# A change to a kernel

A Trainium2 kernel in raw Bass. Each change is traced through the code before it is run; then its result is given, and at the end why.

## The inputs

From the reference program:

~~~python
D_MODEL = 1024
BATCH = 1
SEQ = 256
DEPTH = 2
N_MIXERS = 2
N_HGRN_LAYERS = (DEPTH + 1) // 2
N_DSA_LAYERS = DEPTH // 2
HGRN_EXPAND = 128
HGRN_HEADS = D_MODEL // HGRN_EXPAND
HGRN_DK = HGRN_EXPAND
HGRN_DV = D_MODEL // HGRN_HEADS
HGRN_CHUNK = 32
ATT_HEADS = 16
ATT_HEAD_DIM = D_MODEL // ATT_HEADS
ATT_KV_HEADS = 2
ATT_GROUP = ATT_HEADS // ATT_KV_HEADS
IDX_HEADS = 8
IDX_HEAD_DIM = 64
TOPK_MAX = 256
Q_BLOCK = 128
DSA_SPLITS = (ATT_HEADS * ATT_HEAD_DIM, ATT_KV_HEADS * ATT_HEAD_DIM, ATT_KV_HEADS * ATT_HEAD_DIM,
              IDX_HEADS * IDX_HEAD_DIM, IDX_HEAD_DIM, IDX_HEADS)
DSA_IN_WIDTH = sum(DSA_SPLITS)
REL_BUCKETS = 32
REL_MAX_DIST = 128
D_FF = 2816
CONV_WIDTH = 3
EPS = 1e-6
NEG_BIG = -1e30
TINY = 1e-30
N_A_LAYERS = DEPTH // 2
N_B_LAYERS = DEPTH - N_A_LAYERS
CHUNK = 128
GMLP_HALF = 2 * D_MODEL
GMLP_GROUPS = 16
GMLP_GROUP_DIM = GMLP_HALF // GMLP_GROUPS
N_HEADS = 8
QK_NOPE = 128
QK_ROPE = 64
V_DIM = 128
KV_RANK = 256
Q_RANK = 512
def setup_inputs(seed=0):
    out = dict(first_inputs(seed))
    for name, value in second_inputs(seed + 1).items():
        if name != "x":
            out[name + "_2"] = value
    return out
def setup_inputs(seed=0):
    import zlib
    import numpy as np
    out = dict(_drawn_inputs(seed))
    spreads = {}
    factors = {'ffn_conv_b': 2.789,
     'ffn_post_g_2': 3.678,
     'mix_pre_g_2': 2.957,
     'gmlp_ln_g_2': 6.76,
     'gmlp_ln_b_2': 6.932,
     'gmlp_b_s_2': 4.459,
     'kv_norm_g_2': 4.174,
     'kv_a_norm_g_2': 4.549,
     'mla_q_norm_g_2': 8.0}
    for name, (base, spread) in spreads.items():
        noise = np.random.default_rng([zlib.crc32(name.encode()), seed]).standard_normal(out[name].shape)
        drawn = base * np.exp(spread * noise) if base else spread * noise
        out[name] = __import__('jax').numpy.asarray(drawn.astype(out[name].dtype))
    for name, factor in factors.items():
        out[name] = (out[name] * factor).astype(out[name].dtype)
    return out
~~~

## The kernel

This version passes the check below. Parts that the changes do not touch are left out, as marked.

~~~python
from contextlib import ExitStack
import numpy as np
import concourse.bass as bass
from concourse import mybir
ALU = mybir.AluOpType
ACT = mybir.ActivationFunctionType
F32 = mybir.dt.float32
F32R = mybir.dt.float32r
I32 = mybir.dt.int32
AX_X = mybir.AxisListType.X
P = 128
L = 256
TB = L // P
D = 1024
KT = D // P
# ... lines 16 to 30 left out
G2 = 16
BUCKETS, MAX_DIST = 32, 128
# ... lines 33 to 70 left out
def bucket_edges():
    n = np.arange(0, L)
    half = BUCKETS // 2
    large = half + (np.log(np.maximum(n, half) / half) / np.log(MAX_DIST / half) * (BUCKETS - half) + 1e-9).astype(int)
    b = np.where(n < half, n, np.minimum(large, BUCKETS - 1))
    return [int(np.argmax(b == k)) for k in range(BUCKETS)] + [L]
def two_blocks_kernel(nc, T, out):
# ... lines 78 to 92 left out
    def rows(w, r, a=0):
        return [(lambda s: s, w[r * P:(r + 1) * P, a:a + CHUNK])]
# ... lines 95 to 102 left out
    phase("hgrn", [feat(hg_in, D + j * P) for j in range(8)] + [feat(hg_in, j * P) for j in range(8)]
          + [rows(T["hgrn_w_in"][0], k, 2 * D) for k in range(8)] + [feat(hg_in, 3 * D + j * P) for j in range(8)]
          + [rows(T["hgrn_w_out"][0], k) for k in range(8)])
    ffn("ffn0")
    ds_out = T["dsa_w_out"][0]
    phase("dsa", [feat(ds_in, 1792, 72)] + [feat(ds_in, 1280 + j * P) for j in range(4)]
          + [feat(ds_in, D), feat(ds_in, 1152)] + [two(ds_in, j * 64, (j + 8) * 64) for j in range(8)]
# ... lines 110 to 113 left out
    phase("gmlp", [rows(T["gmlp_w_in_2"][0], k, 2048 + hf * D) for hf in range(2) for k in range(8)]
          + [feat(gm_in, j * P) for j in range(16)]
          + [rows(T["gmlp_w_out_2"][0], k) for k in range(16)])
    ffn("ffn3")
    phase("kv", [feat(dkv, 0), feat(dkv, P), twice(dkv, 256)])
    ffn("ffn4")
    phase("mla", [None] * 2 + [feat(dq, j * P) for j in range(4)] + [None] * 8
          + [rows(T["mla_w_o_2"][0], k) for k in range(8)])
# ... lines 122 to 137 left out
    with ExitStack() as ctx:
# ... lines 139 to 152 left out
        H = sb("H", [P, TB, D])
        SQ = sb("SQ", [P, KT, L])
# ... lines 155 to 167 left out
        f_sq = sb("f_sq", [P, 2, 2])
        f_b = sb("f_b", [P, 2])
# ... lines 170 to 183 left out
        ps = ctx.enter_context(nc.psum_tensor("ps", [P, 8, 512], F32))
# ... lines 185 to 195 left out
        Vh, Gh, Fg = cut(8 * K1, 2, D), cut(10 * K1, 8, L), cut(12 * K1, 8, L)
# ... lines 197 to 223 left out
        U, V2 = cut(0, G2, L), cut(4 * K1, 2, 2048)
        WS, WST = cut(8 * K1, G2, P), cut(10 * K1, G2, P)
        lng, lnb = cut(12 * K1, 2048), cut(14 * K1, 2048)
        bsB = cut(8 * K1, G2, P)
        lnsum, lnst = cut(16 * K1, 2, 4), cut(16 * K1 + 16, 2, 8)
        junk = SQ[:, :, :].rearrange("p a b -> p (a b)")
        kn, vm = cut(0, 8, L), cut(2 * K1, 2, D)
# ... lines 231 to 242 left out
        sq_flat = SQ[:, :, :].rearrange("p a b -> p (a b)")
        gain_rows = {"mid": cut(10 * K1, D), "p2": cut(11 * K1, D), "gp": cut(12 * K1, D), "p3": cut(10 * K1, D),
                     "p4": cut(11 * K1, D), "mp": cut(10 * K1, D), "p5": cut(11 * K1, D)}
# ... lines 246 to 248 left out
        used = sem("used")
# ... lines 250 to 253 left out
        def S(name):
            if name not in sems:
                sems[name] = sem(name)
            return sems[name]
# ... lines 258 to 263 left out
        X_TILES = [("hg", 8), ("ffn0", 8), ("ds", 8), ("ffn1", 8), ("ffn2", 8), ("gm", 8), ("ffn3", 8), ("kv", 8),
                   ("ffn4", 8), ("ml", 8), ("mq", 4), ("ffn5", 8)]
        INNER = [("kc", 2), ("mq", 4)]
        TURNS = ["hg", "ffn0", "ds", "ffn1", "ffn2", "gm", "ffn3", "kv", "ml", "ffn5"]
        ROWS = TURNS[1:] + ["out"]
        POST = ["p2", "gp", "p3", "p4", "mp", "p5"]
        GAINS_IN = {"mid": 32, "p2": 32, "gp": 48, "p3": 80, "p4": 80, "mp": 112, "p5": 112}
# ... lines 271 to 273 left out
        NORMED = ["ffn2", "gm", "ffn3", "kv", "ml", "ffn5"]
        SLICED = ["ffn2", "ffn3", "kv", "ffn5"]
        QUARTERS = SLICED + ["gm", "ml"]
# ... lines 277 to 296 left out
        def load(sp, c, srcs, n=0, c0=None):
            c0 = c if c0 is None else c0
# ... lines 299 to 305 left out
        def split_hi(act, c0, n=0):
# ... lines 307 to 313 left out
        def split_lo(dve, c0, n=0):
# ... lines 315 to 322 left out
        def mm3(pe, o, whi, wlo, xhi, xlo, first, last, group=True):
            pe.matmul(o, whi, xhi, start=first, stop=False, skip_group_check=not group)
            pe.matmul(o, wlo, xhi, start=False, stop=False, skip_group_check=not group)
            return pe.matmul(o, whi, xlo, start=False, stop=last, skip_group_check=not group)
        def feat_tile(pe, o, c0, m0=0, K=KT, n=0, x_wait=None, xk=0):
            s = c0 % RING
            whi, wlo = wv(s, K)
            for k in range(K):
                if x_wait is not None:
# ... lines 332 to 336 left out
        def feat_pair(pe, o, c0, x_wait=None):
# ... lines 338 to 344 left out
            if x_wait is not None:
# ... lines 346 to 355 left out
        def tok_rows(pe, banks, c0, k, K, blocks=range(TB)):
            s = c0 % RING
            for tb in blocks:
                for hf in range(2):
                    o = ps[:, banks[2 * tb + hf], :]
                    f = slice(hf * 512, hf * 512 + 512)
                    t = slice(tb * P, tb * P + P)
                    last = mm3(pe, o, x_hi[:, k, t], x_lo[:, k, t], w_hi[:, s, f], w_lo[:, s, f], k == 0, k == K - 1)
            return last
        def tok_rows_hi_first(pe, banks, c0, k, n):
            s = c0 % RING
            parts = [(ps[:, banks[2 * tb + hf], :], slice(tb * P, tb * P + P), slice(hf * 512, hf * 512 + 512)) for tb, hf in BY_ROWS]
# ... lines 368 to 376 left out
        ORDER = {n: BY_HALF if n in ("hgrn", "ffn0") else BY_ROWS for n in ENDS}
        def out_rows(pe, c0, hi, lo, first, last, name, part=(0, 1, 2, 3)):
            s = c0 % RING
            for i in part:
                tb, hf = ORDER[name][i]
                t = slice(tb * P, tb * P + P)
                f = slice(hf * 512, hf * 512 + 512)
                mm = mm3(pe, ps[:, 4 + 2 * tb + hf, :], hi[:, t], lo[:, t], w_hi[:, s, f], w_lo[:, s, f], first, last)
# ... lines 385 to 428 left out
        def row_square(act, tb):
            nc.scalar.activation(sq_flat[:, tb * D:tb * D + D], H[:, tb, :], ACT.Square, accum_out=ss[:, tb:tb + 1])\
# ... lines 431 to 434 left out
        def root_table(act):
            nc.scalar.activation(warm[:, :], eps6[:, :], ACT.Sqrt)
        def act_roots(act, n):
            for tb in range(1 if n in NORMED else 0, TB):
                row_square(act, tb)
            row_root(act, n)
        def row_root(act, n):
            act.wait_ge(*once("row_sq", n, 2, 2))
            nc.scalar.activation(rt[:, :], ss[:, :], ACT.Sqrt, bias=eps6[:, 0:1], scale=1.0 / D).then_inc(S("row_root"), 1)
        def dve_turned(dve, n, gain, part=range(KT)):
            for k in part:
                dve.wait_ge(*x_tiles("x_hi_done", n, k + 1 if n in SLICED else 2 * (k // 2) + 2))
                nc.vector.scalar_tensor_tensor(x_lo[:, k, :], turn_at(n, k), vcol(*gain(k)), x_hi[:, k, :].bitcast(F32),
                                               ALU.mult, ALU.subtract).then_inc(S("x_lo_done"), 1)
        def dve_roots(dve, n):
            dve.wait_ge(*once("row_root", n))
            nc.vector.reciprocal(r_tok[:, :], rt[:, :]).then_inc(S("row_r"), 1)
            dve.wait_ge(*once("row_r", n))
            for tb in range(TB):
                d = nc.vector.tensor_scalar(diag[:, tb, :], c_ident, r_tok[:, tb:tb + 1], None, ALU.mult)
            d.then_inc(S("diag_done"), 1)
        R_BANK = {n: {"gm": 0, "kv": 0}.get(n, 7) for n in TURNS}
        KV_BANK = (6, 7, 1)
        def pe_spread(pe, n):
            pe.wait_ge(*once("diag_done", n))
            for tb in range(TB):
                mm = pe.matmul(ps[:, R_BANK[n], tb * P:tb * P + P], ones[:, 0:P], diag[:, tb, :], start=True, stop=True)
            mm.then_inc(S("spread"), 1)
        def dve_spread(dve, n):
            dve.wait_ge(*once("spread", n))
            nc.vector.tensor_copy(R[:, :], ps[:, R_BANK[n], 0:L]).then_inc(S("r_done"), 1)
            dve.wait_ge(*once("r_done", n))
        def pe_sum(pe, n, o, K, src):
            for j in range(K):
                pe.wait_ge(*inner("sq_act", n, j + 1))
                mm = pe.matmul(o, ones[:, 0:P], src[:, j, :], start=(j == 0), stop=(j == K - 1))
            mm.then_inc(S("sum_done"), 1)
        def act_post(act, n, name, factor=1.0):
            p = POST.index(n)
            for i, (tb, hf) in enumerate(BY_ROWS):
                acc_complete(act, name, i)
                nc.scalar.activation((gs, sl)[hf].rearrange("p a l -> p (a l)"), ps[:, 4 + 2 * tb + hf, :], ACT.Square,
                                     accum_out=f_sq[:, tb, hf:hf + 1]).then_inc(S("f_sq"), 1)
                if hf:
                    act.wait_ge(S("f_sq"), 4 * p + i + 1)
                    act.wait_ge(S("f_b"), 2 * p + tb + 1)
# ... lines 481 to 509 stand in the diff
        def ffn_sp(sp, f):
            c0 = start[FN[f]]
            def g(i, c, cc):
                load(sp, c, [(lambda s: s.rearrange("p (k m) -> p k m", k=KT), gate_src[f][:, :, bass.ds(i * P, P)])], c0=cc)
            def u(i, c, cc):
                load(sp, c, [(lambda s: s.rearrange("p (k m) -> p k m", k=KT), up_src[f][:, :, bass.ds(i * P, P)])], c0=cc)
            def d(i, c, cc):
                load(sp, c, [(lambda s: s, down_src[f][bass.ds(i * P, P), :])], c0=cc)
            def up_down(i, i0, n=0):
                cc = tile_chunk(c0, i0)
                g(i, cc + RING * n, cc)
                u(i, cc + 1 + RING * n, cc + 1)
                if i0 > 1:
                    d(i - 2, cc + 2 + RING * n, cc + 2)
            for i in range(3):
                up_down(i, i)
            with sp.Fori(1, 10) as n:
                up_down(2 * n + 1, 3, n - 1)
                up_down(2 * n + 2, 4, n - 1)
            up_down(21, 21)
            d(20, c0 + 64, c0 + 64)
            d(21, c0 + 65, c0 + 65)
        def ffn_pe(pe, f):
            c0 = start[FN[f]]
            n_ = FN[f]
            conv = f < 2
            def up_part(i, n, i0):
                par = i0 % 2
                c = tile_chunk(c0, i0)
                for what, read in enumerate(("gate_read", "up_read")):
                    pe.wait_ge(lo_done, c + what + 1 + RING * n)
                    if f == 4 and i0 == 0:
                        if what == 0:
                            pe.wait_ge(*once("r_done", "kv"))
                        else:
                            pe.wait_ge(S("kv_rin"), 1)
                    if i0 >= 2:
                        pe.wait_ge(*tile(read, f, i - 1))
                    xw = n_ if i0 == 0 and what == 0 else None
                    if conv:
                        mm = feat_tile(pe, ps[:, 2 * par + what, 0:L], c + what, x_wait=xw)
                    else:
                        mm = feat_pair(pe, ps[:, 2 * par + what, :], c + what, x_wait=xw)
                    mm.then_inc(used, 1)
            def first_tiles():
                LAG = 2
                pe.wait_ge(lo_done, c0 + 2)
                w = [(ps[:, t, :],) + wv((c0 + t) % RING, KT) for t in range(2)]
                for j in range(KT + LAG):
                    if j < KT:
                        pe.wait_ge(*x_tiles("x_hi_done", n_, j + 1))
                        for o, whi, wlo in w:
                            pe.matmul(o[:, 0:L], wlo[:, j, :], x_hi[:, j, :], start=j == 0, stop=False, skip_group_check=True)
                    k = j - LAG
                    if k >= 0:
                        pe.wait_ge(*x_tiles("x_lo_done", n_, k + 1))
                        if k < 4:
                            turn_late(pe, n_, k + 4)
                        for o, whi, wlo in w:
                            mm = pe.matmul(o, whi[:, k, :], x_both[:, k, :, :].rearrange("p a l -> p (a l)"), start=False,
                                           stop=k == KT - 1, skip_group_check=True)
                            if k == KT - 1:
                                mm.then_inc(used, 1)
            def down_part(i, n, i0, c, part=(0, 1, 2, 3)):
                if 0 in part:
                    pe.wait_ge(lo_done, c + 1 + RING * n)
                    pe.wait_ge(*tile("hid_lo", f, i + 1))
                par = i0 % 2
                mm = out_rows(pe, c, h_hi[:, par, :], h_lo[:, par, :], i0 == 0, i0 == NF - 1, n_, part)
                if 3 in part:
                    mm.then_inc(used, 1)
            if f != 4:
                pe_turn(pe, n_)
            if n_ in SLICED:
                first_tiles()
            else:
                up_part(0, 0, 0)
            if f != 4:
                pe_spread(pe, n_)
            up_part(1, 0, 1)
            if f == 4:
                pe_sum(pe, "kc", ps[:, 7, 0:L], 2, rtmp)
            up_part(2, 0, 2)
            if f != 4:
                pe.wait_ge(*once("r_done", n_))
            else:
                pe.wait_ge(S("kc_v"), 1)
            down_part(0, 0, 0, c0 + 6)
            with pe.Fori(1, 10) as n:
                for i0 in (3, 4):
                    up_part(2 * n + i0 - 2, n - 1, i0)
                    down_part(2 * n + i0 - 4, n - 1, i0 - 2, tile_chunk(c0, i0) + 2)
            up_part(21, 0, 21)
            down_part(19, 0, 19, c0 + 63)
            if conv:
# ... lines 605 to 613 stand in the diff
        def ffn_act(act, f):
            c0 = start[FN[f]]
            n_ = FN[f]
            conv = f < 2
            def high(i, par):
                act.wait_ge(*tile("hid", f, i + 1))
                nc.scalar.activation(h_hi[:, par, :], hid[:, par, :], ACT.Copy).then_inc(S("hid_hi"), 1)
            def half(i, n, i0, what, dst, read, done):
                act.wait_ge(used, tile_chunk(c0, i0) + what + 1 + RING * n)
                if i0 > 0:
                    act.wait_ge(*tile(read, f, i))
                nc.scalar.activation(dst[:, :], ps[:, 2 * (i0 % 2) + what, L:2 * L], ACT.Copy).then_inc(S(done), 1)
            def plain_it(i, n, i0):
                par = i0 % 2
                c = tile_chunk(c0, i0) + HI_AHEAD
                split_hi(act, c, n)
                half(i, n, i0, 0, us, "gate_read", "gate_tap")
                split_hi(act, c + 1, n)
                act.wait_ge(*tile("plain_gs", f, i + 1))
                nc.scalar.activation(sl[:, par, :], gs[:, par, :], ACT.Silu).then_inc(S("silu"), 1)
                if i0 > 0:
                    high(i - 1, 1 - par)
                half(i, n, i0, 1, ua, "up_read", "up_tap")
                if i0 > 1:
                    split_hi(act, c + 2, n)
            def it(i, n, i0):
                if not conv:
                    return plain_it(i, n, i0)
                par = i0 % 2
                c = tile_chunk(c0, i0) + HI_AHEAD
                split_hi(act, c, n)
                act.wait_ge(*tile("gate_read", f, i + 1))
                if i0 > 0:
                    act.wait_ge(*tile("silu", f, i))
                nc.scalar.activation(ga[:, :], gs[:, par, :], ACT.Identity, scale=conv_col(2, f, i),
                                     bias=conv_col("b", f, i)).then_inc(S("gate_tap"), 1)
                if i0 > 0:
                    high(i - 1, 1 - par)
                act.wait_ge(*tile("conv_gs", f, i + 1))
                nc.scalar.activation(sl[:, par, :], ga[:, :], ACT.Silu).then_inc(S("silu"), 1)
                split_hi(act, c + 1, n)
                act.wait_ge(*tile("up_read", f, i + 1))
                nc.scalar.activation(ua[:, :], us[:, :], ACT.Identity, scale=conv_col(2, f, NF + i),
                                     bias=conv_col("b", f, NF + i)).then_inc(S("up_tap"), 1)
                if i0 > 1:
                    split_hi(act, c + 2, n)
            if f != 4:
# ... lines 661 to 687 left out
        def conv_dve(dve, f):
            c0 = start[FN[f]]
            def own(k, i, ins=None):
                if ins is not None:
# ... lines 692 to 694 left out
            def tap(src, dst, t, tile):
                return nc.vector.scalar_tensor_tensor(dst[:, t:L], src[:, 0:L - t], conv_col(2 - t, f, tile), dst[:, t:L],
                                                      ALU.mult, ALU.add)
# ... lines 698 to 740 left out
        def plain_dve(dve, f):
            c0 = start[FN[f]]
            def it(i, n, i0):
# ... lines 744 to 748 left out
                nc.vector.tensor_tensor(gs[:, par, :], ps[:, 2 * par, 0:L], us[:, :], ALU.add).then_inc(S("gate_read"), 1)
# ... lines 750 to 759 left out
                nc.vector.tensor_tensor(hid[:, par, :], ps[:, 2 * par + 1, 0:L], ua[:, :], ALU.add).then_inc(S("up_read"), 1)
# ... lines 761 to 763 left out
            for i in range(3):
                it(i, 0, i)
                if f == 4 and i == 1:
                    dve.wait_ge(S("sum_done"), 1)
                    nc.vector.tensor_scalar(RT[:, :], ps[:, 7, 0:L], 1.0 / 256, 1e-6, ALU.mult, ALU.add).then_inc(S("kc_v"), 1)
# ... lines 769 to 801 left out
        def hgrn_pe(pe):
# ... lines 803 to 829 left out
            def score(n, g):
# ... lines 831 to 843 left out
                for hd in range(4 * g, 4 * g + 4):
# ... lines 845 to 847 left out
                    for tb in range(TB):
                        if n < 6:
                            o = (tb * HG + hd) * BLK
                            for j in range(4):
                                t = slice(tb * P + BLK * j, tb * P + BLK * j + BLK)
# ... lines 853 to 929 left out
        def hgrn_act(act):
# ... lines 931 to 945 left out
            def sigmoids(g):
                hd = slice(4 * g, 4 * g + 4)
# ... lines 948 to 973 left out
            for n in range(8):
                split_hi(act, c0 + 16 + n + HI_AHEAD)
                if n == 6:
                    act.wait_ge(S("pd_zero"), 1)
                    act.wait_ge(S("hg_pred"), 6)
                    for j in range(4):
                        t = slice(BLK * j, BLK * j + BLK)
# ... lines 981 to 1013 left out
            def silu(g):
                act.wait_ge(S("hg_g"), 4 * g + 4)
                hd = slice(4 * g, 4 * g + 4)
# ... lines 1017 to 1046 left out
        def rope_angles(dve):
# ... lines 1048 to 1051 left out
            for n, (dst, shift) in enumerate(((us, 0.0), (ua, HALF_PI))):
                linked(dve, nc.vector.tensor_scalar(gs[:, 1, :], gs[:, 0, :], float(1 / (2 * np.pi)), shift / (2 * np.pi),
                                                    ALU.mult, ALU.add))
                linked(dve, nc.vector.tensor_scalar(gs[:, 1, :], gs[:, 1, :], ROUND, None, ALU.add))
                linked(dve, nc.vector.tensor_scalar(gs[:, 1, :], gs[:, 1, :], ROUND, None, ALU.subtract))
                linked(dve, nc.vector.scalar_tensor_tensor(dst[:, :], gs[:, 1, :], -TWO_PI_A, gs[:, 0, :], ALU.mult, ALU.add))
                linked(dve, nc.vector.scalar_tensor_tensor(dst[:, :], gs[:, 1, :], -TWO_PI_B, dst[:, :], ALU.mult, ALU.add))
                linked(dve, nc.vector.scalar_tensor_tensor(dst[:, :], gs[:, 1, :], -TWO_PI_C, dst[:, :], ALU.mult, ALU.add))
                linked(dve, nc.vector.tensor_scalar(dst[:, :], dst[:, :], shift, 3.1415925, ALU.add, ALU.min))
                nc.vector.tensor_scalar(dst[:, :], dst[:, :], -3.1415925, None, ALU.max).then_inc(S("ang"), 1)
        def hgrn_dve(dve):
# ... lines 1063 to 1070 left out
            def decays(g):
                hd = slice(4 * g, 4 * g + 4)
# ... lines 1073 to 1077 left out
            def first(g):
                hd = slice(4 * g, 4 * g + 4)
                dve.wait_ge(S("hg_fq"), 12 + 4 * g)
                nc.vector.tensor_tensor(flat(Qd[:, hd, :]), flat(Fg[:, hd, :]), flat(qq[:, hd, :]), ALU.mult).then_inc(S("hg_up"), 1)
            def widen(n, g):
                h = 2 ** (n - 1)
                hd = slice(4 * g, 4 * g + 4)
# ... lines 1085 to 1099 left out
            for t in range(16):
# ... lines 1101 to 1109 left out
                if t == 3:
# ... lines 1111 to 1114 left out
                    nc.vector.tensor_scalar(lbt[:, 3, :], lbt[:, 2, :], -1.0, 1.0, ALU.mult, ALU.add).then_inc(S("lb_done"), 1)
                if t == 9:
                    decays(0)
                if t == 12:
                    first(0)
                if t == 13:
                    decays(1)
            first(1)
# ... lines 1123 to 1140 left out
            def gated(g):
                two = slice(2 * g, 2 * g + 2)
# ... lines 1143 to 1146 left out
            def lows(g):
                two = slice(2 * g, 2 * g + 2)
# ... lines 1149 to 1171 left out
                    rope_angles(dve)
            dve_residual(dve, "hgrn", S("h_rows"))
        def dve_residual(dve, name, h_sem):
            for i, (tb, hf) in enumerate(ORDER[name]):
                acc_complete(dve, name, i)
                f = slice(hf * 512, hf * 512 + 512)
                nc.vector.tensor_tensor(H[:, tb, f], H[:, tb, f], ps[:, 4 + 2 * tb + hf, :], ALU.add).then_inc(h_sem, 1)
        DSA_COUNT = {"lps": 8, "lsb": 16, "mn": 16, "exp": 32, "tps": 16, "pt": 16, "ops": 8, "xhi": 8, "xlo": 8}
        def att_pe(pe, n, NH, per, c_out, logits, value, between):
            def out_part(t, part=(0, 1, 2, 3)):
                return out_rows(pe, c_out + t, x_hi[:, t, :], x_lo[:, t, :], t == 0, t == KT - 1, "mla", part)
            for h in range(-1, NH + 5):
                g = h + 1
                if g < NH:
                    if g >= 2:
                        pe.wait_ge(S("at_lsb"), DSA_COUNT["lsb"] + g - 1)
                    logits(g, ps[:, g % 2, 0:ATT_W]).then_inc(S("at_lps"), 1)
                between(h)
                g = h - 2
                if 0 <= g < NH:
                    pe.wait_ge(S(f"{n}_pn"), 2 * g + 2)
                    if g >= 1:
                        pe.wait_ge(S("at_pt"), DSA_COUNT["pt"] + g)
                    for m in range(3):
                        mm = pe.transpose(ps[:, 2, m * P:m * P + P], pr[:, g % 4, m * P:m * P + P], c_ident)
                    mm.then_inc(S("at_tps"), 1)
                g = h - 5
                if 0 <= g < NH and g % per == per - 1:
                    t = g // per
                    pe.wait_ge(lo_done, c_out + t + 1)
                    pe.wait_ge(S("at_xlo"), DSA_COUNT["xlo"] + t + 1)
                    if t < KT - 2:
                        out_part(t).then_inc(used, 1)
                    else:
                        out_part(t, (0, 1))
                g = h - 3
                if 0 <= g < NH:
                    pe.wait_ge(S("at_pt"), DSA_COUNT["pt"] + g + 1)
                    t = g // per
                    if g % per == 0 and t >= 1:
                        pe.wait_ge(S(f"{n}_osb"), t)
                    w = P // per
                    p0 = (g % per) * w
                    o = ps[p0:p0 + w, 3, 0:L]
                    v = lambda tb: value(g, tb)
                    pe.matmul(o[:, 0:P], v(0), pT[:, g % 2, 0:P], start=True, stop=True)
                    pe.matmul(o[:, P:L], v(0), pT[:, g % 2, P:L], start=True, stop=False)
# ... lines 1219 to 1226 stand in the diff
                if 0 <= g < NH and g % per == per - 1:
                    t = g // per
                    act.wait_ge(S("at_ops"), DSA_COUNT["ops"] + t + 1)
                    if t >= 2:
                        act.wait_ge(S("at_xlo"), DSA_COUNT["xlo"] + t - 1)
                    nc.scalar.activation(oS[:, t % 2, :], ps[:, 3, 0:L], ACT.Copy).then_inc(S(f"{n}_osb"), 1)
                if h < NH:
                    act.wait_ge(S("at_mn"), DSA_COUNT["mn"] + 2 * h + 2)
                    if h >= 4:
                        act.wait_ge(S("at_tps"), DSA_COUNT["tps"] + h - 3)
                    s_ = st[:, h % 4, :]
                    nc.scalar.activation(pr[:, h % 4, 0:P], lg[:, h % 2, 0:P], ACT.Exp, bias=s_[:, 0:1], scale=-1.0,
                                         accum_out=s_[:, 2:3]).then_inc(S("at_exp"), 1)
                    nc.scalar.activation(pr[:, h % 4, P:ATT_W], lg[:, h % 2, P:ATT_W], ACT.Exp, bias=s_[:, 1:2], scale=-1.0,
                                         accum_out=s_[:, 3:4]).then_inc(S("at_exp"), 1)
                between(h)
                if 0 <= h - 4 < NH:
                    t = h - 4
                    act.wait_ge(S(f"{n}_osb"), t + 1)
                    nc.scalar.activation(x_hi[:, t, :], oS[:, t % 2, :], ACT.Copy).then_inc(S("at_xhi"), 1)
                g = h - 2
                if 0 <= g < NH:
                    act.wait_ge(S("at_tps"), DSA_COUNT["tps"] + g + 1)
                    nc.scalar.activation(pT[:, g % 2, :], ps[:, 2, 0:ATT_W], ACT.Copy).then_inc(S("at_pt"), 1)
                if 0 <= h - 4 < NH:
                    split_hi(act, c_out + h - 4 + HI_AHEAD)
        def att_dve(dve, n, NH, per, c_out, scale, bias, between):
            for h in range(NH + 5):
                g = h - 2
                if 0 <= g < NH:
                    s_ = st[:, g % 4, :]
                    dve.wait_ge(S("at_exp"), DSA_COUNT["exp"] + 2 * g + 2)
                    nc.vector.reciprocal(s_[:, 4:6], s_[:, 2:4]).then_inc(S(f"{n}_rc"), 1)
                if h < NH:
                    dve.wait_ge(S("at_lps"), DSA_COUNT["lps"] + h + 1)
                    nc.vector.scalar_tensor_tensor(lg[:, h % 2, :], ps[:, h % 2, 0:ATT_W], -scale, bias(dve, h),
                                                   ALU.mult, ALU.subtract).then_inc(S("at_lsb"), 1)
                if 0 <= g < NH:
                    dve.wait_ge(S(f"{n}_rc"), g + 1)
                    nc.vector.tensor_scalar(pr[:, g % 4, 0:P], pr[:, g % 4, 0:P], s_[:, 4:5], None, ALU.mult)\
                        .then_inc(S(f"{n}_pn"), 1)
                    nc.vector.tensor_scalar(pr[:, g % 4, P:ATT_W], pr[:, g % 4, P:ATT_W], s_[:, 5:6], None, ALU.mult)\
                        .then_inc(S(f"{n}_pn"), 1)
                if h < NH:
                    dve.wait_ge(S("at_lsb"), DSA_COUNT["lsb"] + h + 1)
                    s_ = st[:, h % 4, :]
# ... lines 1273 to 1291 left out
        def dsa_pe(pe):
# ... lines 1293 to 1299 left out
            def dots(j):
# ... lines 1301 to 1310 left out
                for a, b, c in ((0, 0, P), (P, P, L)):
                    for i in range(2):
                        h = 2 * j + i
                        r = slice(64 * i, 64 * i + 64)
# ... lines 1315 to 1343 left out
            def logits(j):
# ... lines 1345 to 1352 left out
                for a, b, c in ((0, 0, P), (P, P, L)):
                    for i in range(2):
                        r = slice(64 * i, 64 * i + 64)
# ... lines 1356 to 1425 left out
        def dsa_act(act):
# ... lines 1427 to 1456 left out
            def exps(j, i):
# ... lines 1458 to 1461 left out
                for tb, w in ((0, slice(i * P, i * P + P)), (1, slice(2 * P + i * L, 2 * P + i * L + L))):
# ... lines 1463 to 1486 left out
        def dsa_dve(dve):
# ... lines 1488 to 1496 left out
            def weigh(h):
# ... lines 1498 to 1503 left out
                for tb, w in ((0, slice(0, P)), (1, slice(P, ATT_W))):
                    nc.vector.scalar_tensor_tensor(IS[:, w], r[:, w], wI[:, tb, h:h + 1], (IS if h else c_caus)[:, w],
                                                   ALU.mult, ALU.add).then_inc(S("ds_is" if tb else "ds_is0"), 1)
            def round_(j):
                dve.wait_ge(S("ds_is0"), 8)
                dve.wait_ge(S("ds_is"), 8)
                for tb, w in ((0, slice(0, P)), (1, slice(P, ATT_W))):
# ... lines 1511 to 1532 left out
            nc.vector.tensor_tensor(mask_r, maskA, c_caus, ALU.add).then_inc(S("ds_mask"), 1)
# ... lines 1534 to 1577 left out
        def mid_act(act):
            for tb in range(TB):
                act.wait_ge(S("h4"), 2 * tb + 2)
                a_linked(act, nc.scalar.activation(sq_flat[:, tb * D:tb * D + D], H[:, tb, :], ACT.Square, accum_out=ss[:, tb:tb + 1]))
                nc.scalar.activation(rt[:, tb:tb + 1], ss[:, tb:tb + 1], ACT.Sqrt, bias=eps6[:, 0:1], scale=1.0 / D)\
                    .then_inc(S("mid_root"), 1)
        def mid_dve(dve):
            dve_residual(dve, "ffn1", S("h4"))
            dve.wait_ge(S("h4"), 4)
            dve.wait_ge(S("in_gain"), GAINS_IN["mid"])
            for tb in range(TB):
                dve.wait_ge(S("mid_root"), tb + 1)
                linked(dve, nc.vector.reciprocal(f_r[:, tb:tb + 1], rt[:, tb:tb + 1]))
                for f in row_slices(tb, "ffn2"):
# ... lines 1592 to 1595 left out
        def gmlp_pe(pe):
            c0 = start["gmlp"]
            pe_turn(pe, "gm")
            for hf in range(2):
                if hf:
                    pe.wait_ge(S("gm_wst"), 4)
                for k in range(KT):
                    c = c0 + 8 * hf + k
                    pe.wait_ge(lo_done, c + 1)
                    if not hf:
                        tok_rows_hi_first(pe, V_BANKS[0], c, k, "gm").then_inc(used, 1)
                    else:
                        tok_rows(pe, V_BANKS[1], c, k, KT).then_inc(used, 1)
                    if c == c0 + 5:
                        pe.wait_ge(*x_tiles("x_lo_done", "gm", KT))
                        pe.wait_ge(S("gm_ws"), 1)
                        for g in range(G2):
                            mm = pe.transpose(ps[:, V_BANKS[1][g // 4], (g % 4) * P:(g % 4) * P + P], WS[:, g, :], c_ident)
                            if g % 4 == 3:
                                mm.then_inc(S("gm_wps"), 1)
            pe.wait_ge(S("gm_v"), 4)
            pe_spread(pe, "gm")
            pe.wait_ge(*once("r_done", "gm"))
            def out_part(k, part=(0, 1, 2, 3)):
                hi, lo = gated(k)
                return out_rows(pe, c0 + 32 + k, hi, lo, k == 0, k == G2 - 1, "gmlp", part)
            def spatial(g):
                if g % 4 == 0:
                    pe.wait_ge(S("gm_ln"), 2 * (g // 4) + 2)
                if g < 4:
                    pe.wait_ge(S("gm_us"), 13 + g)
                else:
                    pe.wait_ge(S("gm_sv"), g - 3)
                for tb in range(TB):
                    mm = pe.matmul(ps[:, g % 4, tb * P:tb * P + P], V2[:, tb, g * P:g * P + P], WST[:, g, :], start=True, stop=True)
                mm.then_inc(S("gm_sp"), 1)
            for t in range(16):
                pe.wait_ge(lo_done, c0 + 17 + t)
                if t in (2, 3):
                    pe.wait_ge(S("gm_v"), t + 3)
                if t >= 4:
                    pe.wait_ge(S("gm_us"), t - 3)
                feat_tile(pe, ps[:, t % 4, 0:L], c0 + 16 + t).then_inc(used, 1)
                if t == 14:
                    spatial(0)
                    spatial(1)
            pe.wait_ge(S("gm_v"), 8)
            spatial(2)
            for k in range(G2):
                pe.wait_ge(lo_done, c0 + 33 + k)
                pe.wait_ge(S("gm_glo"), k + 1)
                if k < G2 - 2:
                    out_part(k).then_inc(used, 1)
                else:
# ... lines 1650 to 1657 stand in the diff
            act_roots(act, "gm")
            def values(hf):
                act.wait_ge(used, c0 + 8 + 8 * hf)
                for tb in range(TB):
                    for q in range(2):
                        nc.scalar.activation(V2[:, tb, hf * D + q * 512:hf * D + q * 512 + 512], ps[:, V_BANKS[hf][2 * tb + q], :],
                                             ACT.Gelu_apprx_tanh, scale=r_tok[:, tb:tb + 1],
                                             accum_out=lnsum[:, tb, 2 * hf + q:2 * hf + q + 1]).then_inc(S("gm_v"), 1)
            for k in range(KT):
                split_hi(act, c0 + k + HI_AHEAD)
            for b in range(4):
                act.wait_ge(S("gm_wps"), b + 1)
                nc.scalar.activation(WST[:, 4 * b:4 * b + 4, :].rearrange("p a b -> p (a b)"), ps[:, V_BANKS[1][b], :], ACT.Copy)\
                    .then_inc(S("gm_wst"), 1)
            act.wait_ge(*once("row_r", "gm"))
            split_hi(act, c0 + 8 + HI_AHEAD)
            values(0)
            for k in range(1, KT):
                split_hi(act, c0 + 8 + k + HI_AHEAD)
            values(1)
            def high(g):
                act.wait_ge(S("gm_g"), g + 1)
                nc.scalar.activation(gated(g)[0], hid[:, g % 2, :], ACT.Copy).then_inc(S("gm_ghi"), 1)
            for t in range(16):
                split_hi(act, c0 + 16 + t + HI_AHEAD)
                if t == 15:
                    high(0)
                    high(1)
                act.wait_ge(S("gm_us"), t + 1)
                nc.scalar.activation(U[:, t, :], gs[:, t % 2, :], ACT.Gelu_apprx_tanh).then_inc(S("gm_u"), 1)
                if t in (1, 2):
                    tb = t - 1
                    act.wait_ge(S("gm_mean"), tb + 1)
                    if tb:
                        act.wait_ge(S("gm_var"), tb)
                    nc.scalar.activation(junk, V2[:, tb, :], ACT.Square, bias=lnst[:, tb, 1:2], accum_out=lnst[:, tb, 2:3])\
                        .then_inc(S("gm_var"), 1)
                if t == 3:
                    act.wait_ge(S("gm_var"), 2)
                    for tb in range(TB):
                        nc.scalar.activation(lnst[:, tb, 3:4], lnst[:, tb, 2:3], ACT.Sqrt, bias=eps5[:, 0:1], scale=1.0 / 2048)\
                            .then_inc(S("gm_std"), 1)
            for g in range(G2):
                if g + 2 < G2:
                    high(g + 2)
                split_hi(act, c0 + 32 + g + HI_AHEAD)
            root_table(act)
            act_post(act, "gp", "gmlp")
            early_square(act, "ffn3")
        def gmlp_dve(dve):
            c0 = start["gmlp"]
            dve.wait_ge(S("in_ws"), 16)
            nc.vector.tensor_tensor(WS, WS, c_tri.unsqueeze(1).broadcast_to([P, G2, P]), ALU.mult).then_inc(S("gm_ws"), 1)
            dve_roots(dve, "gm")
            for k in range(16):
                split_lo(dve, c0 + k + AHEAD)
            dve_spread(dve, "gm")
# ... lines 1715 to 1724 left out
            def layer_norm(q, part=range(6)):
                w = slice(q * 512, q * 512 + 512)
                v = [V2[:, tb, w] for tb in range(TB)]
                step = lambda x: x.then_inc(S("gm_step"), 1)
                for n in part:
                    tb = n % 2
                    if n < 2:
                        step(nc.vector.tensor_scalar(v[tb], v[tb], lnst[:, tb, 1:2], lnst[:, tb, 4:5], ALU.add, ALU.mult))
# ... lines 1733 to 1735 left out
                    else:
                        dve.wait_ge(S("gm_step"), 4 * q + tb + 3)
                        nc.vector.tensor_tensor(v[tb], v[tb], lnb[:, w], ALU.add).then_inc(S("gm_ln"), 1)
            def front(g):
# ... lines 1740 to 1742 left out
                nc.vector.tensor_tensor(sv[:, :].rearrange("p (b t) -> p b t", b=TB),
                                        ps[:, g % 4, 0:L].rearrange("p (b t) -> p b t", b=TB), b, ALU.add).then_inc(S("gm_sv"), 1)
# ... lines 1745 to 1769 left out
            for g in range(G2):
                if g + 2 < G2:
                    front(g + 2)
                if g + 1 < G2:
# ... lines 1774 to 1781 left out
        def dve_rope(dve, n, i, x, bank):
# ... lines 1783 to 1788 left out
            nc.vector.tensor_tensor(x, rtmp[:, 0, :], rtmp[:, 1, :], ALU.add).then_inc(S(f"{n}_rope"), 1)
        def kv_pe(pe):
            c0 = start["kv"]
            pe_turn(pe, "kv")
            pe.wait_ge(lo_done, c0 + 2)
            w = [(ps[:, KV_BANK[t], 0:L],) + wv((c0 + t) % RING, KT) for t in range(3)]
            def key_slice(k, tiles):
                pe.wait_ge(*x_tiles("x_hi_done", "kv", k + 1))
# ... lines 1797 to 1799 left out
                pe.wait_ge(*x_tiles("x_lo_done", "kv", k + 1))
                if k < 4 and len(tiles) > 1:
                    turn_late(pe, "kv", k + 4)
# ... lines 1803 to 1813 left out
            for k in range(4, KT):
                key_slice(k, w)
                if k == 5:
                    pe_spread(pe, "kv")
        def kv_act(act):
            c0 = start["kv"]
            act_turned(act, "kv", lambda j: ("kv_norm_g_2", j), c0)
            act_roots(act, "kv")
            for t in range(2):
                split_hi(act, c0 + t + HI_AHEAD)
            act.wait_ge(*x_tiles("x_lo_done", "kv", KT))
            for k in range(KT):
# ... lines 1826 to 1831 left out
                nc.scalar.activation(x_hi[:, k, :], turn_at("kv", k), ACT.Copy, scale=vcol("ffn_pre_g_2", 16 + k))\
                    .then_inc(S("x_hi_done"), 1)
            split_hi(act, c0 + 2 + HI_AHEAD)
        def kv_dve(dve):
            c0 = start["kv"]
            split_lo(dve, c0 + AHEAD)
            dve_roots(dve, "kv")
            split_lo(dve, c0 + 1 + AHEAD)
            dve_spread(dve, "kv")
            for k in range(KT):
                dve.wait_ge(*x_tiles("x_hi_done", "ffn4", k + 1))
                nc.vector.scalar_tensor_tensor(x_lo[:, k, :], turn_at("kv", k), vcol("ffn_pre_g_2", 16 + k),
# ... lines 1844 to 1850 left out
        def mla_pe(pe):
            c0 = start["mla"]
            def value_chunk(n):
# ... lines 1854 to 1858 left out
                for tb in range(TB):
                    t = slice(tb * P, tb * P + P)
# ... lines 1861 to 1864 left out
            pe_turn(pe, "ml")
            value_chunk(1)
            for t in range(4):
# ... lines 1868 to 1870 left out
                feat_tile(pe, ps[:, t, 0:L], c0 + 2 + t, x_wait="ml" if t == 0 else None).then_inc(used, 1)
                if t == 1:
                    pe.wait_ge(S("kv_v"), 4)
                    pe_spread(pe, "ml")
                    pe_rope(pe, "kv", 0, kr, 6)
            pe.wait_ge(*once("r_done", "ml"))
            def key_tile(h):
# ... lines 1878 to 1885 left out
                m = slice((h % 4) * P, (h % 4) * P + P)
# ... lines 1887 to 1915 left out
            pe_rope(pe, "ml", 0, qr[:, 0, :], 4)
            rope_tile(2)
            pe_rope(pe, "ml", 1, qr[:, 1, :], 5)
            rope_tile(3)
            pe_rope(pe, "ml", 2, qr[:, 2, :], 6)
            query_tile(0)
            pe_rope(pe, "ml", 3, qr[:, 3, :], 7)
            query_tile(1)
            def logits(h, o):
                q = slice(64 * (h % 2), 64 * (h % 2) + 64)
                pe.wait_ge(S("ml_rope"), h // 2 + 1)
                pe.wait_ge(S("ml_q"), h + 1)
                for out, t, s in ((o[:, 0:P], slice(0, P), slice(0, P)), (o[:, P:ATT_W], slice(P, L), slice(0, L))):
# ... lines 1929 to 1938 left out
        def mla_act(act):
# ... lines 1940 to 1945 left out
            act_turned(act, "ml", lambda j: ("mix_pre_g_2", 8 + j), c0)
            split_hi(act, c0 + 4)
            value_rows(1)
            act_roots(act, "ml")
# ... lines 1950 to 1990 left out
        def mla_dve(dve):
            c0 = start["mla"]
            split_lo(dve, c0 + AHEAD)
            dve_roots(dve, "ml")
            split_lo(dve, c0 + 1 + AHEAD)
            dve_spread(dve, "ml")
            for t in range(4):
# ... lines 1998 to 2000 left out
                if t == 1:
                    dve_rope(dve, "kv", 0, kr, 6)
# ... lines 2003 to 2016 left out
            for i in range(4):
                dve_rope(dve, "ml", i, qr[:, i, :], 4 + i)
# ... lines 2019 to 2047 left out
        def _(sp):
# ... lines 2049 to 2064 left out
            for i, (tb, hf) in enumerate(BY_ROWS):
                sp.wait_ge(*rows_of("out", i + 1))
                sp.dma_start(out[0, tb * P:tb * P + P, hf * 512:hf * 512 + 512], H[:, tb, hf * 512:hf * 512 + 512])\
# ... lines 2068 to 2070 left out
        def _(pool):
# ... lines 2072 to 2095 left out
            def gain(n, src):
                pool.dma_start(gain_rows[n], src.broadcast_to([P, D])).then_inc(S("in_gain"), 16)
# ... lines 2098 to 2112 left out
            pool.wait_ge(*rows_of("kv", row_parts("kv")))
# ... lines 2114 to 2116 left out
            pool.wait_ge(*rows_of("ml", row_parts("ml")))
            gain("p5", T["ffn_post_g_2"][1, 1:2])
        @block.scalar
        def _(act):
# ... lines 2121 to 2131 left out
            early_square(act, "gm")
# ... lines 2133 to 2136 left out
            early_square(act, "kv")
# ... lines 2138 to 2140 left out
            early_square(act, "ml")
# ... lines 2142 to 2146 left out
        def _(dve):
# ... lines 2148 to 2161 left out
            dve_turned(dve, "gm", lambda j: ("mix_pre_g_2", j))
# ... lines 2163 to 2167 left out
            dve_turned(dve, "kv", lambda j: ("kv_norm_g_2", j), range(4))
            split_lo(dve, start["kv"] + 2)
            dve_turned(dve, "kv", lambda j: ("kv_norm_g_2", j), range(4, KT))
# ... lines 2171 to 2174 left out
            dve_turned(dve, "ml", lambda j: ("mix_pre_g_2", 8 + j))
# ... lines 2176 to 2197 left out
def kernel(**inputs):
# ... lines 2199 to 2210 left out
    out = nc.dram_tensor("out_0", (1, L, D), F32, kind="ExternalOutput").ap()
# ... lines 2212 to 2214 left out
~~~

## The check

Each version is built for the chip and then run in the instruction-level simulator with its race detector on. The run must end, and the outputs must be finite and agree with the reference within bounds. A version can fail by a data race, a semaphore race, a deadlock, NaN or inf, wrong values, a read of memory that it has not written, or a refusal by the build. The simulator fills memory that was never written with NaN and refuses most reads of bytes that still belong to an earlier tile.

## Change 1, to the kernel above

~~~diff
--- before.py
+++ after.py
@@ -481,29 +481,47 @@
                     nc.scalar.activation(f_rt[:, tb:tb + 1], f_sq[:, tb, 1:2], ACT.Sqrt, bias=f_b[:, tb:tb + 1],
                                          scale=1.0 / (D * factor ** 2)).then_inc(S("f_rt"), 1)
         POST_NEXT = {"p2": "gm", "gp": "ffn3", "p3": "kv", "p4": "ml", "mp": "ffn5", "p5": "out"}
-        def row_slices(tb, n):
+        def row_slices(tb, n, half=None):
             w = 256 if tb and n in QUARTERS else 512
-            return [slice(a, a + w) for a in range(0, D, w)]
+            first, end = (0, D) if half is None else (half * 512, half * 512 + 512)
+            return [slice(a, a + w) for a in range(first, end, w)]
         def dve_post(dve, n, name, factor=1.0):
             p = POST.index(n)
             g = gain_rows[n]
-            for tb in range(TB):
-                for hf in range(2):
-                    if not hf and not tb:
-                        dve.wait_ge(S("in_gain"), GAINS_IN[n])
-                    dve.wait_ge(S("f_sq"), 4 * p + 2 * tb + hf + 1)
-                    f = slice(hf * 512, hf * 512 + 512)
-                    if not hf:
-                        nc.vector.tensor_scalar(f_b[:, tb:tb + 1], f_sq[:, tb, 0:1], 1.0 / (D * factor ** 2), 1e-6 / factor ** 2,
-                                                ALU.mult, ALU.add).then_inc(S("f_b"), 1)
-                    nc.vector.tensor_tensor(sq_flat[:, tb * D + hf * 512:tb * D + hf * 512 + 512], ps[:, 4 + 2 * tb + hf, :], g[:, f],
-                                            ALU.mult).then_inc(S("f_gain"), 1)
+            dve.wait_ge(S("in_gain"), GAINS_IN[n])
+            def partial(tb):
+                dve.wait_ge(S("f_sq"), 4 * p + 2 * tb + 1)
+                nc.vector.tensor_scalar(f_b[:, tb:tb + 1], f_sq[:, tb, 0:1], 1.0 / (D * factor ** 2), 1e-6 / factor ** 2,
+                                        ALU.mult, ALU.add).then_inc(S("f_b"), 1)
+            def gained(tb, hf):
+                dve.wait_ge(S("f_sq"), 4 * p + 2 * tb + hf + 1)
+                f = slice(hf * 512, hf * 512 + 512)
+                nc.vector.tensor_tensor(sq_flat[:, tb * D + hf * 512:tb * D + hf * 512 + 512], ps[:, 4 + 2 * tb + hf, :], g[:, f],
+                                        ALU.mult).then_inc(S("f_gain"), 1)
+            def inverse(tb):
                 dve.wait_ge(S("f_rt"), 2 * p + tb + 1)
                 linked(dve, nc.vector.reciprocal(f_r[:, tb:tb + 1], f_rt[:, tb:tb + 1]))
-                dve.wait_ge(S("f_gain"), 4 * p + 2 * tb + 2)
-                for f in row_slices(tb, POST_NEXT[n]):
+            def rows(tb, hf):
+                dve.wait_ge(S("f_gain"), 4 * p + 2 * tb + hf + 1)
+                for f in row_slices(tb, POST_NEXT[n], hf):
                     nc.vector.scalar_tensor_tensor(H[:, tb, f], sq_flat[:, tb * D:tb * D + D][:, f],
                                                    f_r[:, tb:tb + 1], H[:, tb, f], ALU.mult, ALU.add).then_inc(S("h_rows"), 1)
+            partial(0)
+            gained(0, 0)
+            gained(0, 1)
+            inverse(0)
+            rows(0, 0)
+            rows(0, 1)
+            partial(1)
+            gained(1, 0)
+            bank_7_next = POST_NEXT[n] in ("gm", "kv", "ml")
+            if bank_7_next:
+                gained(1, 1)
+            inverse(1)
+            rows(1, 0)
+            if not bank_7_next:
+                gained(1, 1)
+            rows(1, 1)
         FN = [f"ffn{f}" for f in range(6)]
         def tile_chunk(c0, i0):
             return c0 + (2 * i0 if i0 < 3 else 3 * i0 - 2)
@@ -605,9 +623,9 @@
                 down_part(20, 0, 20, c0 + 64)
                 down_part(21, 0, 21, c0 + 65)
             else:
-                for tb in range(TB):
-                    down_part(20, 0, 20, c0 + 64, (2 * tb, 2 * tb + 1))
-                    down_part(21, 0, 21, c0 + 65, (2 * tb, 2 * tb + 1))
+                for part in ((0, 1), (2,), (3,)):
+                    down_part(20, 0, 20, c0 + 64, part)
+                    down_part(21, 0, 21, c0 + 65, part)
         def conv_col(name, f, tile):
             return vec[:, bass.ds(VROW["ffn_conv_w" if name != "b" else "ffn_conv_b"]
                                   + (f * 132 + name * 44 if name != "b" else f * 44) + tile, 1)]
@@ -1219,8 +1237,10 @@
                     mm = pe.matmul(o[:, P:L], v(1), pT[:, g % 2, L:L + P], start=False, stop=True)
                     if g % per == per - 1:
                         mm.then_inc(S("at_ops"), 1)
-            out_part(KT - 2, (2, 3)).then_inc(used, 1)
-            out_part(KT - 1, (2, 3)).then_inc(used, 1)
+            out_part(KT - 2, (2,))
+            out_part(KT - 1, (2,))
+            out_part(KT - 2, (3,)).then_inc(used, 1)
+            out_part(KT - 1, (3,)).then_inc(used, 1)
         def att_act(act, n, NH, per, c_out, between):
             for h in range(NH + 5):
                 g = h - 4
@@ -1650,8 +1670,10 @@
                     out_part(k, (0, 1))
                 if k + 3 < G2:
                     spatial(k + 3)
-            out_part(G2 - 2, (2, 3)).then_inc(used, 1)
-            out_part(G2 - 1, (2, 3)).then_inc(used, 1)
+            out_part(G2 - 2, (2,))
+            out_part(G2 - 1, (2,))
+            out_part(G2 - 2, (3,)).then_inc(used, 1)
+            out_part(G2 - 1, (3,)).then_inc(used, 1)
         def gmlp_act(act):
             c0 = start["gmlp"]
             act_turned(act, "gm", lambda j: ("mix_pre_g_2", j), c0)
~~~

### Trace

**Step 1. Hunks.**
- `row_slices` gains `half`, which limits the column range.
- `dve_post` is split into `partial`, `gained`, `inverse` and `rows`. Among others it touches `f_sq`, `f_b`, `f_rt`, `f_r`, `sq_flat`, `H`, PSUM banks 4 to 7, and semaphores `in_gain`, `f_sq`, `f_b`, `f_gain`, `f_rt`, `h_rows`.
- The `ffn_pe` tail for non-conv layers now uses parts `(0, 1)`, `(2,)`, `(3,)` over chunks 64 and 65, touching banks 4 to 7 and `used`.
- The `att_pe` tail splits `(2, 3)` into `(2,)` twice, then `(3,)` twice.
- The `gmlp_pe` tail is split the same way.

**Step 2. Are the row slices the same, in the same order?** With tb=0, w=512: half 0 gives 0:512 and half 1 gives 512:1024, two increments. With tb=1 and next phase "ffn3" (in `QUARTERS`), w=256: half 0 gives 0:256 and 256:512, half 1 gives 512:768 and 768:1024, four increments. For "out", w=512 gives one per half. The order `rows(0,0), rows(0,1), rows(1,0), rows(1,1)` repeats the old order, so every `h_rows` count names the same columns as before. `mid_dve` calls without `half` and gets 0 to D.

**Step 3. Do the `f_gain` waits match?** `gained` runs in the order (0,0), (0,1), (1,0), (1,1) on both branches. For p=0, `rows(0,0)` waits for 1, `rows(0,1)` for 2, `rows(1,0)` for 3, `rows(1,1)` for 4. Each value is the count after the `gained` that wrote the half being read. On the other branch `gained(1,1)` precedes `rows(1,1)` in program order, so 4 is reachable. For p=5 the values are 21 to 24. Only DVE increments this semaphore. The same-engine read-after-write through `sq_flat`, which the Trainium skill's VectorE page says needs a semaphore, therefore has one.

**Step 4. Can ACT and DVE block each other?** ACT, for i=0: square, `f_sq`=4p+1. For i=1: square, 4p+2, then `act.wait_ge(S("f_b"), 2 * p + tb + 1)`, i.e. 2p+1, then the root. DVE: `partial(0)` waits 4p+1 and gives f_b 2p+1; `gained(0,0)` and `gained(0,1)` wait 4p+1 and 4p+2; `inverse(0)` waits f_rt 2p+1. For tb=1: `partial(1)` waits 4p+3, gives 2p+2; `gained(1,0)` waits 4p+3; ACT squares bank 7, 4p+4, sees f_b 2p+2 and writes the root; `inverse(1)` waits 2p+2. Nothing ACT needs stands behind something of DVE that needs ACT. `partial(1)` does come before `inverse(1)` on both branches, which was the point to test. No cycle exists.

**Step 5. Same bank, two engines in the epilogue?** `gained(1,0)` reads bank 6 after f_sq 4p+3, so the ACT read of bank 6 has completed. ACT may then read bank 7, a different bank. `gained(1,1)` reads bank 7 after f_sq 4p+4. PE now writes bank 7 while ACT or DVE read bank 6; the PSUM page allows different banks.

**Step 6. PE tails.** ffn: for part `(0, 1)` chunks 64 and 65 satisfy `if 0 in part` and wait on `lo_done` and `hid_lo`. For `(2,)` and `(3,)` no wait is needed, because PE already passed those waits in program order. `if 3 in part: mm.then_inc(used, 1)` fires once per chunk, in order 64 then 65, after both chunks' last reads of their own slot. `h_hi[:, 0]` and `h_hi[:, 1]` hold tiles 20 and 21, and no later tile overwrites them. Bank 6 gets tile 20 (not last) then 21 (last); bank 7 likewise. Each bank still receives all its matmuls in the same order, with `stop` on the final one.
Attention: chunk KT-2 increments at its `(3,)`, then KT-1; there are two `used` increments, as before. Its `(2,)` calls have no `used` increment and need none. gmlp: the same, with `gated(14)` and `gated(15)` both read to the end. After `spatial(15)` no further gated tile is written. The next phase's writes to `x_hi` follow turns that PE issues after these matmuls, and matmuls complete in order.

**Step 7. Does the accumulation signal survive?** The end of `out_rows` and `acc_complete` are left out. The printed part loops `for i in part` and sets `mm` each time. Banks end in order 0, 1, 2, 3 as before, so a per-part count keeps its meaning, and a signal for part 3 taken from `used` would still be the last increment.

**Step 8. Is bank 7 overwritten before `gained(1,1)` reads it?** For next phases "ffn3", "ffn5" and "out", `rows(1,0)` is released before bank 7 is read. This opens turns of columns k=0..3, then x_hi, then `first_tiles` for those k. `first_tiles` writes `ps[:, t, :]`, t=0,1: banks 0 and 1. `turn_late(k+4)` needs columns from 512 up, hence `rows(1,1)`. `pe_spread` writes bank 7, but waits `diag_done`, which `dve_roots` gives after `dve_post` in DVE order. `up_part(1)` uses banks 2 and 3 after that.
The remaining writer is the turn itself; its banks are left out (`turn_at`). In "kv", banks 6, 7, 1 take the keys and 0 takes R, which leaves 2 to 5 for the same four-deep turn. A turn placed in bank 6 or 7 would also clash with rows of block 0 being turned early. That points to 2 to 5, but no printed line settles it.

**Step 9. The `bank_7_next` phases.** For "kv", `KV_BANK = (6, 7, 1)` and `key_slice(0)` may start once k=0 has been turned, which needs `rows(1,0)`. There `gained(1,1)` is issued before `rows(1,0)`, and DVE is strict FIFO, so its read of bank 7 is done before that `h_rows` arrives. "gm" and "ml" take the same branch. POST_NEXT never names "ffn2", "ffn4", so no phase lacks a branch.

**Step 10. `sq_flat` against the next phase.** The late `gained(1,1)` writes `sq_flat[:, 1536:2048]`. `early_square` presumably squares row block 0 into 0:1024; its body is left out, but `act_roots` begins at tb=1 for `NORMED`, which fits. `row_square(1)` writes 1024:2048, yet follows `act_turned`, which needs all eight turned tiles and so `rows(1,1)`. No overlap.

**Step 11. Names and operands.** The inner `rows` shadows the outer helper only inside `dve_post`. Instructions and their operands are those of the old code, with `H`, `sq_flat` and PSUM legal for DVE; each still has at most one PSUM input. The hoisted `in_gain` wait was first already.

**Step 12. Weighing.** Counts, order and termination all close. The riskiest new access is the read of `ps[:, 7, :]` by `gained(1,1)` after `rows(1,0)` when "ffn3" or "ffn5" follows; `pe.wait_ge(*once("diag_done", n))` closes the spread, and the `first_tiles` banks 0 and 1 close the matmuls. Only the unseen turn banks leave a residue, which would be a data race. The forecast is a pass.

Verdict before the run: it passes the check (chance of passing: 87 in 100).

### Result

The version passed the check.

## Why change 1 passed

A near version failed with a data race:

~~~text
PsumBankConflict: PSUM bank conflict (core 0): PE WRITE(ps) and the earlier DVE READ(ps) both use PSUM bank 7, partitions 0-31, and nothing orders them: the earlier instruction is DVE instruction #1459 and engine PE is only synchronized with DVE instructions through #1458.
Prior Instruction I-5283 : DVE TensorTensor wait:S[f_sq]>=12 out=[dt.float32@SQ_set+1536:[[2048, 128], [1, 512]]] in=[dt.float32@ps_set+3584:[[4096, 128], [1, 512]], dt.float32@A_set+10752:[[17408, 128], [1, 512]]] op=AluOpType.mult  update:S[f_gain]++1
[cut]
~~~

From that version to this one:

~~~diff
--- before.py
+++ after.py
@@ -515,7 +515,11 @@
             partial(1)
             gained(1, 0)
+            bank_7_next = POST_NEXT[n] in ("gm", "kv", "ml")
+            if bank_7_next:
+                gained(1, 1)
             inverse(1)
             rows(1, 0)
-            gained(1, 1)
+            if not bank_7_next:
+                gained(1, 1)
             rows(1, 1)
         FN = [f"ffn{f}" for f in range(6)]
~~~

The riskiest point is the block-1, second-half read of bank 7 in `gained(1, 1)`, now that half rows are released separately. `rows(1, 0)` raises `h_rows`, which lets PE turn the first columns before the second half is finished.

For "p3" the next phase is "kv". There `KV_BANK = (6, 7, 1)` makes bank 7 a key tile's output, and the first wait of `key_slice` for k=0 is only for `x_hi_done` of the first column tile; its wait for `x_lo_done`, which DVE gives after `dve_post`, comes later. The line `if bank_7_next: gained(1, 1)` puts the read ahead of `inverse(1)` and `rows(1, 0)` on DVE. The `h_rows` increments that PE's chain waits for therefore come after the read.

The near version issued `gained(1, 1)` after `rows(1, 0)`. Its message shows `wait:S[f_sq]>=12`, which is 4·2+4, so p=2, "p3". The input `ps_set+3584` is 7·512, bank 7. The gain `A_set+10752` is 10·1024+512, the second half of the "p3" row. PE was synchronized through DVE #1458 and the read was #1459. #1458 is likely the last slice of `rows(1, 0)`, and the PE write is likely a key matmul, since the printed text cuts that side off.

Ahead of "ffn3" and "ffn5" the late read is safe. `first_tiles` uses banks 0 and 1, and `pe_spread` on bank 7 waits for `diag_done`, which comes later in DVE order.

On a chip. No chip run of this version is shown, and a pass in the simulator leaves that open.

The trace in hindsight. The forecast was right. Step 9 decided it: it names `KV_BANK`, the early `key_slice(0)` and the branch that reads bank 7 first, and the near version's message confirms that hazard.

Step 4 is false in "Nothing ACT needs stands behind something of DVE that needs ACT". ACT's wait for `f_b` 2p+2 stands behind `inverse(0)`, which waits for ACT's `f_rt` 2p+1. No cycle follows, because ACT issues that root before it comes to the wait.

Step 6 is false in "After `spatial(15)` no further gated tile is written". `spatial(15)` is issued at k=12 and supplies tile 15, so `high(15)` writes `gated(15)[0]` after it. `out_part(15)` is still sound, because no tile numbered above 15 exists.

Step 8 guessed turn banks 2 to 5. The pass shows that the turns do not collide with the late read in the simulator, but it does not print their banks. Step 7 rested on the left-out `acc_complete`, and step 10 on the left-out body of `early_square`. The simulator raised no fault in either place.

To carry over. When an epilogue releases part of its rows before it has read its last PSUM bank, list the banks that the next phase writes once it has those rows alone, separately for each next phase, and check that every read of those banks is issued ahead of the release.
